# A change to a kernel

A Trainium2 kernel in raw Bass. Each change is traced through the code before it is run; then its result is given, and at the end why.

## The inputs

From the reference program:

~~~python
D_MODEL = 1024
BATCH = 1
SEQ = 512
DEPTH = 2
GRID_W = 64
CTX_LEN = 256
HEAD_DIM = 64
A_HEADS = D_MODEL // 128
A_KV_HEADS = A_HEADS // 4
A_GROUP = A_HEADS // A_KV_HEADS
B_HEADS = D_MODEL // 256
B_VDIM = 2 * HEAD_DIM
A_WIDTH = A_HEADS * HEAD_DIM
B_WIDTH = B_HEADS * B_VDIM
D_MIX = A_WIDTH + B_WIDTH
A_Q = A_HEADS * HEAD_DIM
A_KV = A_KV_HEADS * HEAD_DIM
B_QK = B_HEADS * 2 * HEAD_DIM
B_V = B_HEADS * B_VDIM
COL_SIZES = (A_Q, A_KV, A_KV, B_QK, B_QK, B_V)
D_IN = sum(COL_SIZES)
D_FF = ((8 * D_MODEL // 3 + 127) // 128) * 128
CONV_W = 3
Q_BLOCK = 128
ROPE_THETA = 10000.0
EPS = 1e-6
kernel_name = "hybrid_gqa_diffattn_convffn_dit"
_drawn_inputs = setup_inputs
def setup_inputs(seed: int = 0) -> dict:
    key = jax.random.key(seed)
    ks = jax.random.split(key, 24)
    f32 = jnp.float32
    nrm = lambda k, shape, s: jax.random.normal(k, shape, f32) * s
    return {
        "x": nrm(ks[0], (BATCH, SEQ, D_MODEL), 1.0),
        "c": nrm(ks[1], (BATCH, D_MODEL), 1.0),
        "ctx": nrm(ks[2], (BATCH, CTX_LEN, D_MODEL), 1.0),
        "c_ctx": nrm(ks[3], (D_MODEL,), 1.0),
        "w_ada": nrm(ks[4], (DEPTH, D_MODEL, 6 * D_MODEL), 0.3 * D_MODEL ** -0.5),
        "b_ada": nrm(ks[5], (DEPTH, 6 * D_MODEL), 0.02),
        "g_attn": 1.0 + nrm(ks[6], (DEPTH, D_MODEL), 0.02),
        "w_in": nrm(ks[7], (DEPTH, D_MODEL, D_IN), D_MODEL ** -0.5),
        "g_qa": 1.0 + nrm(ks[8], (DEPTH, HEAD_DIM), 0.02),
        "g_ka": 1.0 + nrm(ks[9], (DEPTH, HEAD_DIM), 0.02),
        "lam_q1": nrm(ks[10], (DEPTH, HEAD_DIM), 0.1),
        "lam_k1": nrm(ks[11], (DEPTH, HEAD_DIM), 0.1),
        "lam_q2": nrm(ks[12], (DEPTH, HEAD_DIM), 0.1),
        "lam_k2": nrm(ks[13], (DEPTH, HEAD_DIM), 0.1),
        "g_sub": 1.0 + nrm(ks[14], (DEPTH, B_VDIM), 0.02),
        "w_o": nrm(ks[15], (DEPTH, D_MIX, D_MODEL), D_MIX ** -0.5),
        "g_ffn": 1.0 + nrm(ks[16], (DEPTH, D_MODEL), 0.02),
        "w_up": nrm(ks[17], (DEPTH, D_MODEL, 2 * D_FF), D_MODEL ** -0.5),
        "conv_w": nrm(ks[18], (DEPTH, CONV_W, 2 * D_FF), CONV_W ** -0.5),
        "conv_b": nrm(ks[19], (DEPTH, 2 * D_FF), 0.02),
        "w_down": nrm(ks[20], (DEPTH, D_FF, D_MODEL), D_FF ** -0.5),
        "g_final": 1.0 + nrm(ks[21], (D_MODEL,), 0.02),
    }
def setup_inputs(seed=0):
    import zlib
    import numpy as np
    out = dict(_drawn_inputs(seed))
    spreads = {}
    factors = {'g_attn': 8.0,
     'g_qa': 8.0,
     'g_ka': 8.0,
     'lam_q1': 8.0,
     'lam_k1': 8.0,
     'lam_q2': 4.483,
     'lam_k2': 3.747,
     'g_sub': 8.0,
     'g_ffn': 8.0,
     'conv_b': 8.0,
     'g_final': 2.742}
    for name, (base, spread) in spreads.items():
        noise = np.random.default_rng([zlib.crc32(name.encode()), seed]).standard_normal(out[name].shape)
        drawn = base * np.exp(spread * noise) if base else spread * noise
        out[name] = __import__('jax').numpy.asarray(drawn.astype(out[name].dtype))
    for name, factor in factors.items():
        out[name] = (out[name] * factor).astype(out[name].dtype)
    return out
~~~

## The kernel

This version passes the check below. Parts that the changes do not touch are left out, as marked.

~~~python
import math
from contextlib import ExitStack
import concourse.bass as bass
from concourse import mybir
D = 1024
DEPTH = 2
SEQ, CTX = 512, 256
TOK = SEQ + CTX
GRID_W = 64
P = 128
HD = 64
KT = D // P
# ... lines 13 to 15 left out
SCALE = HD ** -0.5
N_ADA = 6 * KT
UNIT = 1024
PARTS = [8, 8, FF_TILES - 16]
IN_TILES = 3 * A_HEADS // 4 + 3 * B_HEADS
FIRST_TILES = 2
B_TILE = 6
HEAD_ROWS = 2 * (B_TILE - 1)
LAYER_UNITS = IN_TILES + KT + 2 * FF_TILES + len(PARTS) * KT
N_UNITS = DEPTH * LAYER_UNITS
RAW, RING = 2, 4
PROBS = 8
TURNS = 2
# ... lines 29 to 34 stand in the diff
STATS_AT, SPREAD_AT = 2, 4
MID_SLOTS = 12
LAM_INIT = [0.8 - 0.6 * math.exp(-0.3 * l) for l in range(DEPTH)]
S_IDENT, S_ONES = 0, 128
S_BADA = 256
S_GATTN = S_BADA + DEPTH * N_ADA
S_GFFN = S_GATTN + DEPTH * KT
S_GFIN = S_GFFN + DEPTH * KT
S_CONV = S_GFIN + KT
S_GSUB = S_CONV + DEPTH * 2 * FF_TILES * 4
S_GQ = S_GSUB + DEPTH
S_GK = S_GQ + DEPTH
S_SEL = S_GK + DEPTH
S_C = S_SEL + 5 * HEAD_ROWS
S_END = S_C + 2 * KT
# ... lines 50 to 91 left out
    for g, j, half in a_order:
# ... lines 93 to 98 left out
    for n, it in enumerate(items):
# ... lines 100 to 104 left out
    def spread(a, b, n):
        return [a + (b - a) * i / n for i in range(n)]
# ... lines 107 to 166 left out
        before = rope_free.get(u < 12)
# ... lines 168 to 389 left out
    for it in items:
# ... lines 391 to 415 left out
    first = [p for x in units[:FIRST_TILES] for p in x["P"]]
    if l > 0:
        first = [x["P"][g] for g in range(2) for x in units[:FIRST_TILES]]
# ... lines 419 to 430 left out
def backbone(nc, x_in, cc_in, small_in, lam_in, tab_in, sel_in, first_in, ada_in, w_in, out, x_spill):
# ... lines 432 to 438 left out
    KB = 1024
    R_X = base
    R_H = R_X + 32 * KB
    R_QKV = R_H + 48 * KB
    R_O = R_QKV + 54 * KB
    R_W = R_O + 24 * KB
    R_TAB = R_W + 40 * KB
    R_SMALL = R_TAB + 4 * KB
    at = [R_SMALL]
    def place(name, shape, dt, offset):
        return nc.alloc_sbuf_tensor_at(name, shape, dt, offset=offset)
# ... lines 450 to 481 left out
    c_bc = place("c_bc", [P, 2, D], f32, R_X + 24 * KB)
# ... lines 483 to 487 left out
    oh = place("oh", [P, KT, TOK], f32r, R_QKV)
    ol = place("ol", [P, KT, TOK], f32r, R_QKV + 24 * KB)
    a_hi = place("a_hi", [P, 8, TOK], f32r, R_QKV)
    a_lo = place("a_lo", [P, 8, TOK], f32r, R_QKV + 24 * KB)
    o_sb = place("o_sb", [P, KT, TOK], f32, R_O)
    conv_g = place("conv_g", [P, TOK], f32, R_O)
    conv_v = place("conv_v", [P, TOK], f32, R_O + 3 * KB)
# ... lines 495 to 501 stand in the diff
    junk_lead = place("junk_lead", [P, D], bf16, R_O + 16 * KB)
    ada_mid = place("ada_mid", [P, MID_SLOTS, D], f32, R_H)
    lamv = place("lamv", [P, DEPTH, 4, HD], f32, R_O)
    w_raw = place("w_raw", [P, RAW, UNIT], f32, R_W)
    w_hi = place("w_hi", [P, RING, UNIT], f32r, R_W + 8 * KB)
    w_lo = place("w_lo", [P, RING, UNIT], f32r, R_W + 24 * KB)
    tabs = place("tabs", [P, 2, SEQ], f32, R_TAB)
    sm = small("sm", [P, S_END])
    mod = small("mod", [P, 2, DEPTH * N_ADA])
    ada_sum = small("ada_sum", [P, 2, 4])
    gs1 = small("gs1", [P, 2, KT])
    gs2 = small("gs2", [P, 2, KT])
    silu_cols = small("silu_cols", [P, KT, 2])
# ... lines 515 to 525 left out
    n_sd = small("n_sd", [P, 24])
    n_r = small("n_r", [P, 24])
    assert at[0] <= nc.sbuf_usable_end, (at[0], nc.sbuf_usable_end)
    def ada_place(c, i=0):
        if isinstance(i, int) and c < 3 * KT:
            return ada_lead[c % 2], c_bc, junk_lead
        return ada_b[c % 2], c_bc, ada_junk
    def raw_of(y):
        return a_raw[y["u"]] if y["u"] < B_TILE else b_raw[y["u"] % 2]
    def halves_of(y):
        u = y["u"]
        if u == 0:
# ... lines 538 to 542 left out
    ident = sm[:, S_IDENT:S_IDENT + P]
    ones = sm[:, S_ONES:S_ONES + P]
    ctx = ExitStack()
    with ctx:
        ps = ctx.enter_context(nc.psum_tensor("ps", [P, 8, 512], f32))
        def sem(name):
            return ctx.enter_context(nc.semaphore(name))
        small_loaded = sem("small_loaded")
        x_loaded = sem("x_loaded")
# ... lines 552 to 558 stand in the diff
        first_ada_loaded = [sem(f"first_ada_loaded{i}") for i in range(FIRST_ADA // FIRST_GROUP)]
        ada_used = sem("ada_used")
        w_loaded = [sem("w_loaded0"), sem("w_loaded1")]
        w_hi_done = sem("w_hi_done")
        w_lo_done = sem("w_lo_done")
        unit_done = sem("unit_done")
        tail_done = sem("tail_done")
# ... lines 566 to 585 left out
        mid_loaded = [sem(f"mid_loaded{i}") for i in range((MID_END - MID_ADA) // ADA_GROUP)]
# ... lines 587 to 702 left out
        def _(sp):
            def load_unit(c, i=0, first=False):
                if not first:
                    sp.wait_ge(w_lo_done, 4 * i + (c - RAW + 1))
                sp.dma_start(w_raw[:, c % RAW, :], w_in[4 * i + c, :, :]).then_inc(w_loaded[c % RAW], 16)
            def load_ada(c, i=0, first=False):
                if not first:
                    sp.wait_ge(ada_used, 4 * i + (c - 1))
                sp.dma_start(ada_place(c, i)[0][:, :], ada_in[4 * i + c, :, :]).then_inc(ada_loaded[c % 2], 16)
            def load_c(dst=c_bc):
                sp.dma_start(dst[:, :, :].rearrange("p a k -> p (a k)"),
                             cc_in.partition_broadcast(P)).then_inc(c_loaded, 16)
            def units(a, b):
                for c, n, turns in unit_runs(a, b):
                    if turns > 1:
                        with sp.Fori(0, turns) as i:
                            for j in range(n):
                                load_unit(c + j, i)
                    else:
                        for j in range(n):
                            load_unit(c + j)
# ... lines 724 to 738 stand in the diff
                if l > 0:
                    sp.wait_ge(x_spilled, 16 * l)
                sp.wait_ge(proj_done, plans[l]["units"][0]["P"][-1]["no"])
                sp.dma_start(sel_rows[:, :, :].rearrange("p a b -> p (a b)"), sel_in).then_inc(sel_loaded, 16)
            a = FIRST_ADA
# ... lines 744 to 752 left out
            def load_mid(g):
                first = g * ADA_GROUP
                b = slice(first % MID_SLOTS, first % MID_SLOTS + ADA_GROUP)
                a = slice(MID_ADA + first, MID_ADA + first + ADA_GROUP)
                if first >= MID_SLOTS:
                    sp.wait_ge(ada_used, MID_ADA + first + ADA_GROUP - MID_SLOTS)
                sp.dma_start(ada_mid[:, b, :], ada_in[a, :, :].rearrange("a p k -> p a k")).then_inc(mid_loaded[g], 16)
# ... lines 760 to 794 left out
        def _(pool):
# ... lines 796 to 808 left out
            def mixing(plan):
                for x in plan["order"]["POOL"]:
                    if x["kind"] == "WL":
                        split_unit(x["c"])
                    elif x["kind"] == "R1":
# ... lines 814 to 818 left out
                        elif y["temps"]:
                            for done in scores_done:
                                pool.wait_ge(done, y["temps"]["no"])
# ... lines 822 to 829 left out
                    else:
# ... lines 831 to 834 left out
                            pool.wait_ge(probs_done, x["CB"]["no"])
                        buf = p_sb[:, it["slots"][x["lane"]], 0:k]
# ... lines 837 to 843 stand in the diff
                mixing(plans[l])
                units(wo_unit(l) + RING, min(unit0(l + 1) + RING, N_UNITS))
        @block.tensor
        def _(pe):
            def spread_stats(s, cols, pieces):
                for k, (bank, col) in enumerate(pieces):
                    r = n_r[:, cols + k:cols + k + 1].broadcast_to([P, P])
                    pe.wait_ge(scales_done, stat_index(s) + 1)
                    nc.tensor.matmul(ps[:, bank, col:col + P], r, ident, start=True, stop=True).then_inc(spread_done, 1)
            def first_norm_stats():
                pe.wait_ge(sqsum_done, KT)
                for t in range(n_tiles(norms[0])):
# ... lines 856 to 861 stand in the diff
                bank = stats_at(j, i)
                pe.wait_ge(sqsum_done, squares_base(j) + KT + i * TAIL)
                for n, t in enumerate(range(t0, t1, P)):
                    mm = nc.tensor.matmul(ps[:, bank, n:n + 1], sqsum[:, t:t + P], ones[:, 0:1],
                                          start=True, stop=True)
                mm.then_inc(ss_done, 1)
# ... lines 868 to 870 left out
            def tail_units(c, kn, moving, j):
                mh, ml = moving
                for i, (g, t0, t1) in enumerate(parts_of(j)):
                    for n in range(TAIL):
                        if i == 0:
                            pe.wait_ge(w_lo_done, c + n + 1)
                            pe.wait_ge(bank_read, evac_index(c + n) - 3)
                        for k in range(kn):
                            w = ((c + n) % RING, slice(k * P, (k + 1) * P))
                            mm = three(ps[:, bank_of(c + n) + i, 0:t1 - t0],
# ... lines 881 to 1061 left out
            def output_part(c, groups, ks, base):
                pe.wait_ge(w_lo_done, c + 1)
                for k in ks:
                    pe.wait_ge(o_lo_done, base + (k + 1) * len(groups))
                    for g, (t0, t1) in enumerate(groups):
                        col = slice(k * P, (k + 1) * P)
                        mm = three(ps[:, bank_of(c) + g, 0:t1 - t0], (w_hi[:, c % RING, col], w_lo[:, c % RING, col]),
# ... lines 1069 to 1071 left out
            def feature_unit(c, i, groups, kn, moving, wait_bank):
# ... lines 1073 to 1076 left out
                for g, (t0, t1) in enumerate(groups):
                    for k in range(kn):
                        col = slice(k * P, (k + 1) * P)
                        mm = three(ps[:, bank_of(c) + g, 0:t1 - t0], (w_hi[:, c % RING, col], w_lo[:, c % RING, col]),
                                   (mh[:, k, t0:t1], ml[:, k, t0:t1]), k == 0, k == kn - 1)
                mm.then_inc(unit_done, 1)
            def first_units(c, n, norm):
                for j in range(n):
                    pe.wait_ge(w_lo_done, c + j + 1)
                    pe.wait_ge(tail_read, TAIL * (norm - 1) + j + 1)
                for i, (g, t0, t1) in enumerate(parts_of(norm)):
# ... lines 1088 to 1090 left out
                    for k in range(KT):
                        pe.wait_ge(h_lo_done, h_no(norm, k, i) + 1)
                        for j in range(n):
                            w = ((c + j) % RING, slice(k * P, (k + 1) * P))
                            mm = three(part_out(norm, c + j, i),
                                       (w_hi[:, w[0], w[1]], w_lo[:, w[0], w[1]]),
                                       (h_hi[:, k, t0:t1], h_lo[:, k, t0:t1]), k == 0, k == KT - 1)
                            if k == KT - 1 and i == 1:
                                mm.then_inc(unit_done, 1)
                        if i == 0 and k == STATS_AT:
# ... lines 1101 to 1125 stand in the diff
                    for j in range(2):
                        if ks[0] == 0:
                            pe.wait_ge(w_lo_done, c + j + 1)
                            pe.wait_ge(bank_read, evac_index(c + j) - 3)
                        for g, (t0, t1) in enumerate(groups):
                            for k in ks:
                                w = ((c + j) % RING, slice(k * P, (k + 1) * P))
                                mm = three(ps[:, bank_of(c + j) + g, 0:t1 - t0],
                                           (w_hi[:, w[0], w[1]], w_lo[:, w[0], w[1]]),
                                           (a_hi[:, k, t0:t1], a_lo[:, k, t0:t1]), k == 0, k == n - 1)
                        if ks[0] > 0:
                            mm.then_inc(unit_done, 1)
            pe.wait_ge(small_loaded, 32)
            for l in range(DEPTH):
# ... lines 1140 to 1146 stand in the diff
                first = wo_unit(l)
                for j in range(2):
                    output_part(first + j, groups, range(4, KT), sub_oh[l])
                for j in range(2, RING):
                    feature_unit(first + j, 0, groups, KT, (oh, ol), False)
                tail_units(first + RING, KT, (oh, ol), 2 * l + 1)
# ... lines 1153 to 1173 left out
        def _(act):
            A = nc.scalar.activation
            step = Steps(act, act_step)
            def unit_hi(c, i=0):
                if c >= RING:
                    wait_unit(act, c - RING, i)
                act.wait_ge(w_loaded[c % RAW], 32 * i + 16 * (c // RAW + 1))
                A(w_hi[:, c % RING, :], w_raw[:, c % RAW, :], ACT.Copy).then_inc(w_hi_done, 1)
            def stats_sd(s, at, cols, width):
# ... lines 1183 to 1186 left out
                bank, src, dst = at
# ... lines 1188 to 1190 left out
            def part_sd(j, i):
                _, t0, t1 = parts_of(j)[i]
                stats_sd(("norm", j, i), (stats_at(j, i), 0, t0 // P), (t1 - t0) // P, D)
            def part_hi(j, i, k):
                l = j // 2
                sh = 0 if j % 2 == 0 else 3 * KT
                g, t0, t1 = parts_of(j)[i]
# ... lines 1198 to 1212 stand in the diff
            def tail_hi(c, j):
                final = j == len(norms) - 1
                def unit_and_square(n):
                    if c + n + RING < N_UNITS:
                        unit_hi(c + n + RING)
# ... lines 1218 to 1239 left out
            def sqrt_table():
                A(act_scrap[:, :], sm[:, 0:1], ACT.Sqrt)
# ... lines 1242 to 1249 left out
            def mixing(plan):
# ... lines 1251 to 1338 left out
                def output(x):
                    it, n = x["it"], x["it"]["cols"]
                    act.wait_ge(pv_done, x["V"]["no"])
                    if it["kind"] == "A":
                        r = slice(HD * (it["j"] % 2), HD * (it["j"] % 2) + HD)
                        dst = o_sb[r, it["j"] // 2:it["j"] // 2 + 3:2, it["t0"]:it["t1"]]
# ... lines 1345 to 1351 left out
                for x in plan["order"]["ACT"]:
# ... lines 1353 to 1355 left out
                    elif kind == "SD":
                        act.wait_ge(head_ss_done, last_no(plan["ST"]))
                        src = ps[0:HEAD_ROWS, 4:6, :].rearrange("p a b -> p (a b)")[:, 0:TOK]
                        A(head_r[:, :], src, ACT.Sqrt, bias=eps[0:HEAD_ROWS, :], scale=1.0 / HD).then_inc(head_sd_done, 1)
# ... lines 1360 to 1371 left out
                    else:
                        output(x)
# ... lines 1374 to 1387 stand in the diff
            for l in range(DEPTH):
                groups = token_groups(l)
                T = groups[-1][1]
# ... lines 1391 to 1398 left out
                def output_hi(k):
                    for g, (t0, t1) in enumerate(groups):
                        A(oh[:, k, t0:t1], o_sb[:, k, t0:t1], ACT.Copy).then_inc(o_hi_done, 1)
                sqrt_table()
                act.wait_ge(o_copied, last_item["OC"]["no"])
                for b in range(B_HEADS):
                    if b >= 2:
                        act.wait_ge(ss_done, 1 + (B_HEADS + 4) * l + b - 1)
                    A(osq[:, b % 2, 0:T], o_sb[:, 4 + b, 0:T], ACT.Square).then_inc(osq_done, 1)
                    if b >= 1:
                        output_hi(b - 1)
                output_hi(B_HEADS - 1)
                stats_sd(("sub", l, 0), (5, 0, 0), B_HEADS * n_tiles(groups), B_HEADS * 32)
                for k in range(4, KT):
                    act.wait_ge(o_normed, sub_sq[l] + k - 3)
                    output_hi(k)
                if l == 0:
                    act.wait_ge(c_loaded, 32)
                    A(c_bc[:, :, :], c_bc[:, :, :], ACT.Silu).then_inc(c_ready, 1)
                    sqrt_table()
                for d in range(KT - TAIL):
                    act.wait_ge(bank_read, evac_index(wo_unit(l) + d) + 1)
                    unit_hi(wo_unit(l) + d + RING)
                    square_x(d, 2 * l + 1, 0, T, squares_base(2 * l + 1) + d)
                tail_hi(wo_unit(l) + KT - TAIL, 2 * l + 1)
                for part, n in enumerate(PARTS):
                    pair0 = l * FF_TILES + sum(PARTS[:part])
                    A(act_scrap[:, :], sm[:, 0:1], ACT.Silu)
                    def pairs(i, s=0, part=part, pair0=pair0, groups=groups, T=T, l=l):
                        for half in range(2 * s, 2 * s + 2):
                            for gv, buf in enumerate((conv_g, conv_v)):
# ... lines 1430 to 1432 left out
                                act.wait_ge(a_lo_done, 2 * i + (pair0 + half + 1))
                                for g, (t0, t1) in enumerate(groups):
                                    ins = A(buf[:, t0:t1], tile_out(l, c, g), ACT.Identity,
                                            bias=sm[:, bass.ds(8 * i + (wcol + 3), 1)],
                                            scale=sm[:, bass.ds(8 * i + (wcol + 1), 1)])
                                ins.then_inc(conv_started, 1)
                                unit_hi(c + RING, i)
                            act.wait_ge(bank_read, 4 * i + (evac_index(up_unit(l, part) + 2 * half) + 1))
                            A(conv_g[:, 0:T], conv_g[:, 0:T], ACT.Silu).then_inc(silu_done, 1)
                            act.wait_ge(prod_done, 2 * i + (pair0 + half + 1))
# ... lines 1443 to 1466 left out
        def _(dve):
            V = nc.vector
            step = Steps(dve, dve_step)
            def ada_tile(c, streams, i, dst):
                buf, silu_c, junk = ada_place(c, i)
                if isinstance(i, int) and MID_ADA <= c < MID_END:
                    dve.wait_ge(mid_loaded[(c - MID_ADA) // ADA_GROUP], 16)
# ... lines 1474 to 1478 left out
                if not isinstance(i, int) or c > 0:
                    dve.wait_ge(ada_used, 4 * i + c)
                for s in range(streams):
                    ins = V.tensor_tensor_reduce(junk[:, :], w, silu_c[:, s, :], 1.0, 0.0, ALU.mult, ALU.add,
                                                 dst(s))
                    if s == streams - 1:
                        ins.then_inc(ada_used, 1)
                    else:
                        step(ins)
            def ada_straight(a, b, streams=2):
                for c in range(a, b):
                    ada_tile(c, streams, 0, lambda s: mod[:, s, c:c + 1])
            def add_bias(a, b, streams=2):
                dve.wait_ge(ada_used, b)
                for s in range(streams):
                    step(V.tensor_tensor(mod[:, s, a:b], mod[:, s, a:b], sm[:, S_BADA + a:S_BADA + b], ALU.add))
# ... lines 1495 to 1504 stand in the diff
                                                sm[:, gain:gain + KT], ALU.add, ALU.mult))
            def stats_scales(s, at, cols):
                dve.wait_ge(sd_done, stat_index(s) + 1)
                V.reciprocal(n_r[:, at:at + cols], n_sd[:, at:at + cols]).then_inc(scales_done, 1)
            def add_squares(d, t0, t1, n):
                dve.wait_ge(sq_done, n + 1)
                if d > 0:
                    dve.wait_ge(sqsum_done, n)
                    V.tensor_tensor(sqsum[:, t0:t1], sqsum[:, t0:t1], sqt[:, n % 2, t0:t1], ALU.add).then_inc(sqsum_done, 1)
# ... lines 1514 to 1525 left out
            def part_scaled(j, i, k):
                g, t0, t1 = parts_of(j)[i]
                if j == len(norms) - 1:
                    scale, dst, done = sm[:, S_GFIN + k:S_GFIN + k + 1], y_sb[:, k, t0:t1], y_done
                else:
                    gs = gs1 if j % 2 == 0 else gs2
                    scale, dst, done = gs[:, g, k:k + 1], ht[:, k % 2, t0:t1], ht_done
                    if k >= 2:
                        dve.wait_ge(h_lo_done, h_no(j, k - 2, i) + 1)
                V.scalar_tensor_tensor(dst, x_sb[:, k, t0:t1], scale, ps[:, spread_at(j, i), 0:t1 - t0],
                                       ALU.mult, ALU.mult).then_inc(done, 1)
            def part_lo(j, i, k):
                g, t0, t1 = parts_of(j)[i]
                l = j // 2
                sh = 0 if j % 2 == 0 else 3 * KT
                dve.wait_ge(h_hi_done, h_no(j, k, i) + 1)
                V.scalar_tensor_tensor(h_lo[:, k, t0:t1], ht[:, k % 2, t0:t1], mod[:, g, l * N_ADA + sh + k:l * N_ADA + sh + k + 1],
# ... lines 1543 to 1549 stand in the diff
                    for i in range(2):
                        part_scaled(0, i, k)
                    if k >= 1:
# ... lines 1553 to 1556 left out
            def tail(c, gate, j):
                l = (j - 1) // 2
                final = j == len(norms) - 1
                def update_part(i, n):
# ... lines 1561 to 1567 left out
                    V.scalar_tensor_tensor(xs, ps[:, bank_of(c + n) + i, 0:t1 - t0],
                                           mod[:, g, l * N_ADA + gate + d:l * N_ADA + gate + d + 1],
                                           xs, ALU.mult, ALU.add).then_inc(bank_read if i else tail_read, 1)
# ... lines 1571 to 1605 left out
            def mixing(plan):
# ... lines 1607 to 1680 left out
                def output_add(x):
# ... lines 1682 to 1684 left out
                    dst = o_sb[r, it["j"] // 2:it["j"] // 2 + 3:2, it["t0"]:it["t1"]]
                    V.tensor_tensor(dst, ps[HD:P, 6, 0:n].rearrange("p (m t) -> p m t", m=2), dst, ALU.add) \
                        .then_inc(o_added, 1)
                for x in plan["order"]["DVE"]:
# ... lines 1689 to 1713 left out
                        turned_lo(x)
                    else:
# ... lines 1716 to 1721 stand in the diff
                    step(V.tensor_tensor_reduce(ht[:, 0, 0:HD],
                                                lamv[:, l, 2 * n, :], lamv[:, l, 2 * n + 1, :], 1.0, 0.0,
                                                ALU.mult, ALU.add, lamw[:, 2 * l + n:2 * l + n + 1]))
            V.tensor_scalar(gsub[:, 0:1], sm[:, S_GSUB:S_GSUB + 1], 1.0 - LAM_INIT[0], None, ALU.mult) \
# ... lines 1726 to 1731 stand in the diff
                                     ALU.subtract))
                step(V.tensor_scalar(nlam[:, l:l + 1], nlam[:, l:l + 1], -LAM_INIT[l], None, ALU.add))
# ... lines 1734 to 1736 left out
            for l in range(DEPTH):
                groups = token_groups(l)
                T = groups[-1][1]
# ... lines 1740 to 1742 left out
                def o_lo(k):
                    for g, (t0, t1) in enumerate(groups):
                        dve.wait_ge(o_hi_done, sub_oh[l] + k * len(groups) + g + 1)
                        V.tensor_tensor(ol[:, k, t0:t1], o_sb[:, k, t0:t1], oh[:, k, t0:t1].bitcast(f32),
                                        ALU.subtract).then_inc(o_lo_done, 1)
                for k in range(4):
                    o_lo(k)
                stats_scales(s, 0, B_HEADS * nt)
                for b in range(B_HEADS):
                    dve.wait_ge(spread_done, stat_base(s) + (b + 1) * nt)
                    for g, (t0, t1) in enumerate(groups):
                        ins = V.scalar_tensor_tensor(o_sb[:, 4 + b, t0:t1], o_sb[:, 4 + b, t0:t1], gsub[:, l:l + 1],
                                                     ps[:, 6 + g, 0:t1 - t0], ALU.mult, ALU.mult)
                    ins.then_inc(o_normed, 1)
# ... lines 1757 to 1759 left out
                def update(c, gate, x_col):
                    wait_unit(dve, c)
                    for g, (t0, t1) in enumerate(groups):
                        xs = x_sb[:, x_col, t0:t1]
                        ins = V.scalar_tensor_tensor(xs, ps[:, bank_of(c) + g, 0:t1 - t0],
                                                     mod[:, g, l * N_ADA + gate + x_col:l * N_ADA + gate + x_col + 1],
                                                     xs, ALU.mult, ALU.add)
                    ins.then_inc(bank_read, 1)
                dve.wait_ge(x_loaded, 16 * (l + 2))
                if l == 0:
                    add_bias(2 * KT, 3 * KT)
                for d in range(KT - TAIL):
                    update(wo_unit(l) + d, 2 * KT, d)
                    add_squares(d, 0, T, squares_base(2 * l + 1) + d)
                    if l == 0:
                        if d == 0:
                            dve.wait_ge(c_ready, 2)
                        ada_straight(MID_ADA + 4 * d, MID_ADA + 4 * d + 4)
                if l == 0:
                    add_bias(3 * KT, 5 * KT)
                    norm_gains(gs2, 4 * KT, S_GFFN)
                tail(wo_unit(l) + KT - TAIL, 2 * KT, 2 * l + 1)
                for part, n in enumerate(PARTS):
                    pair0 = l * FF_TILES + sum(PARTS[:part])
                    ada0 = 5 * KT + 2 * sum(PARTS[:part]) + (KT if part else 0)
                    def pairs(i, s=0, part=part, pair0=pair0, l=l, groups=groups, T=T, ada0=ada0):
                        for half in range(2 * s, 2 * s + 2):
                            for gv, buf in enumerate((conv_g, conv_v)):
                                c = up_unit(l, part) + 2 * half + gv
                                wcol = S_CONV + (l * 2 * FF_TILES + gv * FF_TILES + sum(PARTS[:part]) + half) * 4
                                dve.wait_ge(conv_started, 4 * i + (2 * (pair0 + half) + gv + 1))
                                for tap in range(2):
                                    w = wcol + 2 * tap
                                    for g, (t0, t1) in enumerate(groups):
                                        dst = buf[:, t0 + 1:t1] if tap == 0 else buf[:, t0:t1 - 1]
                                        n_ = t1 - t0
                                        whole = tile_out(l, c, g)
                                        src = whole[:, 0:n_ - 1] if tap == 0 else whole[:, 1:n_]
                                        ins = V.scalar_tensor_tensor(dst, src, sm[:, bass.ds(8 * i + w, 1)], dst,
# ... lines 1799 to 1801 left out
                                    if tap == 0:
                                        step.wait()
# ... lines 1804 to 1870 left out
    sm = np.zeros((P, S_END), f)
# ... lines 1872 to 1892 left out
    n_first = FIRST_ADA // FIRST_GROUP
    first = np.asarray(w_ada)[0][:, :FIRST_ADA * P].reshape(KT, P, n_first, FIRST_GROUP * P)
    first = np.ascontiguousarray(first.transpose(2, 1, 0, 3).reshape(n_first, P, -1))
# ... lines 1896 to 1907 left out
        for part, n in enumerate(PARTS):
# ... lines 1909 to 1923 left out
~~~

## The check

Each version is built for the chip and then run in the instruction-level simulator with its race detector on. The run must end, and the outputs must be finite and agree with the reference within bounds. A version can fail by a data race, a semaphore race, a deadlock, NaN or inf, wrong values, a read of memory that it has not written, or a refusal by the build. The simulator fills memory that was never written with NaN and refuses most reads of bytes that still belong to an earlier tile. The race detector takes semaphore waits and drains, with what follows from them, as order. Queue order serves between TensorE's matmuls and transposes, except in the row-tile case below; on another engine it does not order a compute instruction's write after an earlier compute instruction's read, whatever the distance. It also counts as data races, when nothing orders them, two engines on one PSUM bank and 32-partition quadrant, reads included; two matmuls from different row tiles of one tiling mode into one bank and quadrant; and two Pool instructions in which different Q7 cores both read or both write the same 16 partitions, the cores being counted from each operand's start partition. A wait on an engine's compute instruction covers its earlier compute instructions. Most reads of SBUF or PSUM bytes last written under another tensor's name are refused, padding included.

## Change 1, to the kernel above

~~~diff
--- before.py
+++ after.py
@@ -29,6 +29,10 @@
 K_STEP = {0: 2, 1: 4}
 FIRST_ADA = 2 * KT
 FIRST_GROUP = 4
+PIECE = 1024
+PIECES = FIRST_GROUP * D // PIECE
+N_PIECES = FIRST_ADA // FIRST_GROUP * PIECES
+HI_RING = 3
 ADA_GROUP = 2
 MID_ADA, MID_END = 3 * KT, 5 * KT
 TAIL = 4
@@ -495,7 +499,10 @@
     sqt = place("sqt", [P, 2, TOK], f32, R_O)
     ht = place("ht", [P, 2, TOK], f32, R_O + 6 * KB)
     ada_first = place("ada_first", [P, FIRST_ADA, D], f32, R_H)
-    mod_row = place("mod_row", [2, FIRST_ADA * P], f32, R_QKV + 20 * KB)
+    first_lo = place("first_lo", [P, FIRST_ADA, D], f32r, R_H)
+    first_hi = place("first_hi", [P, HI_RING, PIECE], f32r, R_QKV + 36 * KB)
+    silu_wide = place("silu_wide", [P, KT, P], f32r, R_QKV + 16 * KB)
+    mod_row = place("mod_row", [4, FIRST_ADA * P], f32, R_QKV + 20 * KB)
     ada_b = [place(f"ada_b{i}", [P, D], f32, R_O + (14 + 4 * i) * KB) for i in range(2)]
     ada_junk = place("ada_junk", [P, D], bf16, R_O + 12 * KB)
     ada_lead = [place(f"ada_lead{i}", [P, D], f32, R_QKV + (28 + 4 * i) * KB) for i in range(2)]
@@ -552,7 +559,12 @@
         c_loaded = sem("c_loaded")
         c_ready = sem("c_ready")
         silu_cols_done = sem("silu_cols_done")
-        mod_row_done = sem("mod_row_done")
+        silu_cleared = sem("silu_cleared")
+        silu_hi_done = sem("silu_hi_done")
+        silu_lo_done = sem("silu_lo_done")
+        first_hi_done = sem("first_hi_done")
+        first_lo_done = sem("first_lo_done")
+        first_used = sem("first_used")
         mod_row_copied = sem("mod_row_copied")
         first_mod_done = sem("first_mod_done")
         ada_loaded = [sem("ada_loaded0"), sem("ada_loaded1")]
@@ -724,15 +736,17 @@
             sp.dma_start(sm[:, :], small_in).then_inc(small_loaded, 16)
             sp.dma_start(lamv[:, :, :, :].rearrange("p l a k -> p (l a k)"), lam_in).then_inc(small_loaded, 16)
             sp.dma_start(x_sb[:, :, :], x_in).then_inc(x_loaded, 16)
-            for n in range(RAW):
-                load_unit(n, first=True)
             n_first = FIRST_ADA // FIRST_GROUP
             for g in range(n_first):
-                if g == n_first - 1:
-                    for n in range(RAW, RING):
-                        load_unit(n)
-                sp.dma_start(ada_first[:, g * FIRST_GROUP:(g + 1) * FIRST_GROUP, :].rearrange("p a k -> p (a k)"),
-                             first_in[g, :, :]).then_inc(first_ada_loaded[g], 16)
+                if g == n_first - 2:
+                    for n in range(RAW):
+                        load_unit(n, first=True)
+                dst = ada_first[:, g * FIRST_GROUP:(g + 1) * FIRST_GROUP, :].rearrange("p a k -> p (a k)")
+                for h in range(2):
+                    half = slice(h * FIRST_GROUP * D // 2, (h + 1) * FIRST_GROUP * D // 2)
+                    sp.dma_start(dst[:, half], first_in[g, :, half]).then_inc(first_ada_loaded[g], 16)
+            for n in range(RAW, RING):
+                load_unit(n)
             load_c()
             sp.dma_start(tabs[:, :, :], tab_in).then_inc(tab_loaded, 16)
             def load_sel(l):
@@ -837,7 +851,8 @@
                         r = x["r"]
                         nc.gpsimd.tensor_tensor(buf, buf, ri[:, r:r + 1].broadcast_to([P, k]),
                                                 ALU.mult).then_inc(scaled_done, 1)
-            for n in range(RING):
+            pool.wait_ge(w_lo_done, RAW)
+            for n in range(RAW, RING):
                 split_unit(n)
             pool.wait_ge(tab_loaded, 16)
             for l in range(DEPTH):
@@ -856,6 +871,7 @@
                     mm = nc.tensor.matmul(ps[:, 5, t:t + 1], sqsum[:, t * P:(t + 1) * P], ones[:, 0:1],
                                           start=True, stop=True)
                 mm.then_inc(ss_done, 1)
+            def first_norm_spread():
                 spread_stats(("norm", 0, 0), 0, [(6 + t // 4, (t % 4) * P) for t in range(n_tiles(norms[0]))])
             def part_stats(j, i):
                 _, t0, t1 = parts_of(j)[i]
@@ -1101,25 +1117,34 @@
                             part_stats(norm, 1)
                         if i == 0 and k == SPREAD_AT:
                             part_spread(norm, 1)
-            def first_modulation():
-                pe.wait_ge(silu_cols_done, 1)
+            def first_modulation(spread):
+                pe.wait_ge(silu_lo_done, 1)
                 width = FIRST_GROUP * P
                 def columns(g):
                     pe.wait_ge(mod_row_copied, g + 1)
                     for c in range(g * FIRST_GROUP, (g + 1) * FIRST_GROUP):
-                        mm = nc.tensor.transpose(ps[:, 4, 2 * c:2 * c + 2], mod_row[:, c * P:(c + 1) * P],
-                                                 ident[0:2, 0:2])
+                        mm = nc.tensor.transpose(ps[:, 4, 4 * c:4 * c + 4], mod_row[:, c * P:(c + 1) * P],
+                                                 ident[0:4, 0:4])
                     mm.then_inc(first_mod_done, 1)
-                for g in range(FIRST_ADA // FIRST_GROUP):
-                    pe.wait_ge(first_ada_loaded[g], 16)
-                    w = ada_first[:, g * FIRST_GROUP:(g + 1) * FIRST_GROUP, :].rearrange("p a k -> p (a k)")
-                    for k in range(KT):
-                        mm = nc.tensor.matmul(ps[0:2, g, 0:width], silu_cols[:, k, :],
-                                              w[:, k * width:(k + 1) * width], start=k == 0, stop=k == KT - 1)
-                    mm.then_inc(mod_row_done, 1)
-                    if g:
-                        columns(g - 1)
-                columns(g)
+                n_first = FIRST_ADA // FIRST_GROUP
+                for g in range(n_first):
+                    w = first_lo[:, g * FIRST_GROUP:(g + 1) * FIRST_GROUP, :].rearrange("p a k -> p (a k)")
+                    for p in range(PIECES):
+                        q = g * PIECES + p
+                        pe.wait_ge(first_lo_done, q + 1)
+                        for k in range(p * KT // PIECES, (p + 1) * KT // PIECES):
+                            at = k * width - p * PIECE
+                            nc.tensor.matmul(ps[:, g, 0:width], silu_wide[:, k, :],
+                                             first_hi[:, q % HI_RING, at:at + width], start=k == 0, stop=False)
+                            mm = nc.tensor.matmul(ps[:, g, 0:width], silu_wide[:, k, :],
+                                                  w[:, k * width:(k + 1) * width], start=False, stop=k == KT - 1)
+                        mm.then_inc(first_used, 1)
+                    if g == 0:
+                        spread()
+                    if g >= 2:
+                        columns(g - 2)
+                for g in range(n_first - 2, n_first):
+                    columns(g)
             def down_start(c, groups, n, pair_end):
                 for ks in (range(n - 2), range(n - 2, n)):
                     pe.wait_ge(a_lo_done, pair_end - n + ks[-1] + 1)
@@ -1140,7 +1165,7 @@
                 groups = token_groups(l)
                 if l == 0:
                     first_norm_stats()
-                    first_modulation()
+                    first_modulation(first_norm_spread)
                 first_tiles(l)
                 mixing(plans[l])
                 sub_stats(l)
@@ -1198,15 +1223,34 @@
                 act.wait_ge(ht_done, h_no(j, k, i) + 1)
                 A(h_hi[:, k, t0:t1], ht[:, k % 2, t0:t1], ACT.Identity,
                   bias=mod[:, g, l * N_ADA + sh + k:l * N_ADA + sh + k + 1]).then_inc(h_hi_done, 1)
+            def piece_hi(q):
+                g, p = divmod(q, PIECES)
+                act.wait_ge(first_ada_loaded[g], 16 * (2 * p // PIECES + 1))
+                if q >= HI_RING:
+                    act.wait_ge(first_used, q - HI_RING + 1)
+                w = ada_first[:, g * FIRST_GROUP:(g + 1) * FIRST_GROUP, :].rearrange("p a k -> p (a k)")
+                A(first_hi[:, q % HI_RING, :], w[:, p * PIECE:(p + 1) * PIECE], ACT.Copy).then_inc(first_hi_done, 1)
+            def copy_row(g):
+                act.wait_ge(first_used, (g + 1) * PIECES)
+                width = FIRST_GROUP * P
+                A(mod_row[:, g * width:(g + 1) * width], ps[0:4, g, 0:width], ACT.Copy).then_inc(mod_row_copied, 1)
+            def first_pieces(g):
+                for p in range(PIECES):
+                    piece_hi(g * PIECES + p)
             def first_norm_hi():
+                first_pieces(0)
                 stats_sd(("norm", 0, 0), (5, 0, 0), n_tiles(norms[0]), D)
+                first_pieces(1)
+                for n in range(RAW):
+                    unit_hi(n)
+                first_pieces(2)
+                copy_row(0)
+                copy_row(1)
+                first_pieces(3)
+                copy_row(2)
+                copy_row(3)
                 for n in range(RAW, RING):
                     unit_hi(n)
-                for g in range(FIRST_ADA // FIRST_GROUP):
-                    act.wait_ge(mod_row_done, g + 1)
-                    width = FIRST_GROUP * P
-                    A(mod_row[:, g * width:(g + 1) * width], ps[0:2, g, 0:width], ACT.Copy) \
-                        .then_inc(mod_row_copied, 1)
                 for k in range(KT):
                     for i in range(2):
                         part_hi(0, i, k)
@@ -1374,14 +1418,15 @@
             act.wait_ge(small_loaded, 32)
             A(silu_cols[:, :, :].rearrange("p k s -> p (k s)"), sm[:, S_C:S_C + 2 * KT], ACT.Silu) \
                 .then_inc(silu_cols_done, 1)
+            act.wait_ge(silu_cleared, 1)
+            act.wait_ge(silu_cols_done, 1)
+            A(silu_wide[:, :, 0:2], silu_cols[:, :, :], ACT.Copy).then_inc(silu_hi_done, 1)
             act.wait_ge(lam_sum, 1)
             A(lamw[:, :], lamw[:, :], ACT.Exp).then_inc(lam_exp, 1)
             sqrt_table()
             act.wait_ge(x_loaded, 16)
             for d in range(KT):
                 square_x(d, 0, 0, TOK, d)
-            for n in range(RAW):
-                unit_hi(n)
             first_norm_hi()
             act.wait_ge(c_loaded, 16)
             A(c_bc[:, :, :], c_bc[:, :, :], ACT.Silu).then_inc(c_ready, 1)
@@ -1495,10 +1540,25 @@
             def first_modulation():
                 dve.wait_ge(first_mod_done, FIRST_ADA // FIRST_GROUP)
                 for s in range(2):
-                    src = ps[:, 4, 0:2 * FIRST_ADA].rearrange("p (c s) -> p c s", s=2)[:, :, s]
-                    step(V.tensor_tensor(mod[:, s, 0:FIRST_ADA], src, sm[:, S_BADA:S_BADA + FIRST_ADA], ALU.add))
+                    src = ps[:, 4, 0:4 * FIRST_ADA].rearrange("p (c s) -> p c s", s=4)
+                    step(V.tensor_tensor(mod[:, s, 0:FIRST_ADA], src[:, :, s], sm[:, S_BADA:S_BADA + FIRST_ADA], ALU.add))
+                    step(V.tensor_tensor(mod[:, s, 0:FIRST_ADA], src[:, :, s + 2], mod[:, s, 0:FIRST_ADA], ALU.add))
                 V.memset(zero[:, :], 0.0).then_inc(ada_used, FIRST_ADA)
                 norm_gains(gs1, KT, S_GATTN)
+            def first_pieces_lo(g):
+                for p in range(PIECES):
+                    q = g * PIECES + p
+                    dve.wait_ge(first_hi_done, q + 1)
+                    part = slice(p * PIECE, (p + 1) * PIECE)
+                    raw, lo = (t[:, g * FIRST_GROUP:(g + 1) * FIRST_GROUP, :].rearrange("p a k -> p (a k)")[:, part]
+                               for t in (ada_first, first_lo))
+                    V.tensor_tensor(lo, raw, first_hi[:, q % HI_RING, :].bitcast(f32), ALU.subtract) \
+                        .then_inc(first_lo_done, 1)
+            def first_units_lo():
+                for c in range(RAW):
+                    dve.wait_ge(w_hi_done, c + 1)
+                    V.tensor_tensor(w_lo[:, c, :], w_raw[:, c, :], w_hi[:, c, :].bitcast(f32), ALU.subtract) \
+                        .then_inc(w_lo_done, 1)
             def norm_gains(gs, scale_at, gain, streams=2):
                 for s in range(streams):
                     step(V.scalar_tensor_tensor(gs[:, s, :], mod[:, s, scale_at:scale_at + KT], 1.0,
@@ -1543,7 +1603,12 @@
                                        h_hi[:, k, t0:t1].bitcast(f32), ALU.add, ALU.subtract).then_inc(h_lo_done, 1)
             def first_norm():
                 s = ("norm", 0, 0)
+                first_pieces_lo(0)
                 stats_scales(s, 0, n_tiles(norms[0]))
+                first_pieces_lo(1)
+                first_units_lo()
+                first_pieces_lo(2)
+                first_pieces_lo(3)
                 first_modulation()
                 dve.wait_ge(spread_done, stat_base(s) + stat_tiles(s))
                 for k in range(KT):
@@ -1716,6 +1781,7 @@
                         output_add(x)
             step.mark(V.memset(eps[:, :], EPS))
             V.memset(zero[:, :], 0.0).then_inc(a_lo_done, 1)
+            V.memset(silu_wide[:, :, :].bitcast(f32), 0.0).then_inc(silu_cleared, 1)
             dve.wait_ge(small_loaded, 32)
             for l in range(DEPTH):
                 for n in range(2):
@@ -1726,6 +1792,9 @@
                 .then_inc(lam_sum, 1)
             step(V.tensor_scalar(gsub[:, 1:2], sm[:, S_GSUB + 1:S_GSUB + 2], 1.0 - LAM_INIT[1], None, ALU.mult))
             step(V.tensor_scalar(gq_scaled[:, :], sm[:, S_GQ:S_GQ + DEPTH], SCALE, None, ALU.mult))
+            dve.wait_ge(silu_hi_done, 1)
+            V.tensor_tensor(silu_wide[:, :, 2:4], silu_cols[:, :, :], silu_wide[:, :, 0:2].bitcast(f32), ALU.subtract) \
+                .then_inc(silu_lo_done, 1)
             dve.wait_ge(lam_exp, 1)
             for l in range(DEPTH):
                 step(V.tensor_tensor(nlam[:, l:l + 1], lamw[:, 2 * l + 1:2 * l + 2], lamw[:, 2 * l:2 * l + 1],
~~~

### Trace

1. Hunks in order.
- Constants: PIECE 1024, PIECES = 4·1024/1024 = 4, N_PIECES 16, HI_RING 3.
- Buffers: `first_lo` lies over `ada_first` at R_H; `first_hi` at R_QKV+36K; `silu_wide` at +16K; `mod_row` grows to 4 rows.
- Semaphores: `mod_row_done` goes; six new ones appear.
- SP: each group of `ada_first` is loaded as two DMAs on one `first_ada_loaded[g]`; unit loads move.
- Pool: splits only units 2 and 3, behind `w_lo_done >= 2`.
- PE: the spread becomes a separate function; `first_modulation` uses hi/lo matmuls into banks 0 to 3 and transposes into bank 4.
- ACT: `piece_hi`, `copy_row`, a new `first_norm_hi` order, `silu_wide[:, :, 0:2]`.
- DVE: two adds per stream in the modulation, `first_pieces_lo`, `first_units_lo`, a memset and a subtract for `silu_wide`.

2. New space. `silu_wide` is 8·128·4 = 4 KB, 16K to 20K. `mod_row` is 2048·4 = 8 KB, 20K to 28K. `ada_lead` is 28K to 36K. `first_hi` is 3·1024·4 = 12 KB, 36K to 48K. These four are disjoint and inside the 54 KB region. What else lies there early is partly left out, so nothing further can be drawn from it.

3. `silu_wide`: who writes all 128 columns before PE reads them? DVE `memset` increments `silu_cleared`. ACT waits for that and for `silu_cols_done`, writes columns 0:2 and increments `silu_hi_done`. DVE waits for it and writes 2:4 with `silu_lo_done`. PE has `pe.wait_ge(silu_lo_done, 1)`, and a wait on a DVE instruction covers the earlier memset. Columns 4:128 are zeros, so the 128 output rows are finite. This chain is complete.

4. Could the start-up deadlock? ACT issues the copy of `silu_hi_done` before `act.wait_ge(lam_sum, 1)`; DVE issues the `lam_sum` producer before waiting for `silu_hi_done`, and `lam_exp` after. ACT needs only `silu_cleared`, the second DVE memset's successor. No cycle.

5. Ring `first_hi`. q=0,1,2 go straight to slots 0,1,2. q=3 waits `first_used >= 1`. PE at q=0 waits `first_lo_done >= 1`, which DVE gives after `first_hi_done >= 1`. So a reuse of slot 0 follows PE's read, and through PE's wait DVE's read too. q=8 waits for 6, q=15 for 13. Each wait names PE work on pieces already split.

6. `first_lo` over `ada_first`: DVE reads raw piece q and writes lo piece q in the same bytes. ACT's read of the raw piece is ordered by `first_hi_done`. PE reads `first_lo`, written under that name. No later instruction reads `ada_first` for that piece. The in-place subtract has identical addressing on both sides, so no shifted overlap arises.

7. PE, ACT and DVE order through the groups. ACT: pieces 0 to 3, `stats_sd`, pieces 4 to 7, units 0 and 1, pieces 8 to 11, rows 0 and 1, pieces 12 to 15, rows 2 and 3. DVE: lo 0 to 3, scales, lo 4 to 7, units lo, lo 8 to 15. PE: group 0, spread (waits `scales_done`), group 1, group 2, columns(0), group 3, columns(1), then columns 2 and 3. `copy_row(0)` waits `first_used >= 4`, `copy_row(1)` 8, `copy_row(2)` 12, `copy_row(3)` 16. columns(0) at g=2 needs row 0, which ACT copies once piece 11 is written and PE has finished four pieces. Nothing waits on a later item of its own chain.

8. Banks. Group g accumulates in bank g with `start` at k=0 only and `stop` at k=7; ACT reads bank g after its last piece. Bank 4 gets transposes at columns 4c, at most 63; DVE reads it after `first_mod_done >= 4`. Statistics stay in 5, spreads in 6 and 7. Is any bank shared while open? Banks 0 to 3 are each owned by one group, so no.

9. Values. Rows 0 and 1 are silu hi for two streams, rows 2 and 3 silu lo, each against w_hi plus w_lo. DVE adds `src[:, :, s]`, bias, then `src[:, :, s + 2]`, with `step` after each. This sums all four products, and k·512 − p·1024 gives at = 0 or 512. The numbers agree.

10. Unit loads. SP issues n=0,1 at g = 2, and n=2,3 after the loop with `w_lo_done >= 1` and `>= 2`. DVE's `first_units_lo` gives 1 and 2; Pool waits for 2 before adding its own, so two engines' increments of `w_lo_done` are ordered. ACT hi 2 waits `w_loaded[0] >= 32`, after `w_raw[0]` was consumed. SP at that point waits on nothing that needs its own later loads, since groups 0 to 3 are all issued first.

11. `first_ada_loaded[g]`. SP runs `for h in range(2)` and issues
`sp.dma_start(dst[:, half], first_in[g, :, half]).then_inc(first_ada_loaded[g], 16)` twice with nothing between. ACT waits `16 * (2 * p // PIECES + 1)`: p=0 gives 16, p=1 gives 16, p=2 gives 32, p=3 gives 32. Does value 16 mean that the first half has landed? The Trainium skill's DMA page says a DMA's increment of 16 is made of separate +1s from engines that finish independently, that completion is not FIFO per issuing engine, and that with two DMAs in flight on one semaphore the later one's early completions can fill the count. So for g=0, eight from h=0 and eight from h=1 reach 16, while part of bytes 0 to 8 KB per partition is unwritten.

12. Does anything order the two DMAs? Between h=0 and h=1 SP has no wait. For g=0 and p=0 ACT's only other wait is absent, since q=0 < HI_RING. The wait of 16 can therefore be met by either DMA's increments. The 32 waits are sound alone. Elsewhere the printed partial waits are separated: `load_unit` on a parity waits for `w_lo_done` once first loads are past, `mid_loaded` has one semaphore per group, and `small_loaded` is awaited only at its total of 32. The new line has no such separation.

13. Weighing. Rings, banks, sums and unit order close. The shared count in steps 11 and 12 does not, and it exists on every schedule, since both DMAs are issued without a wait and ACT waits for 16. The same place also leaves piece 0's bytes unordered with the first DMA, but the nature of the fault is a wait that different increments can meet. The forecast is a semaphore race on `first_ada_loaded[0]`.

Verdict before the run: it fails with a semaphore race (chance of passing: 6 in 100).

### Result

The version failed with a semaphore race.

~~~text
SemaphoreRace: Activation (I-10097) waits for semaphore $115 first_ada_loaded0 >= 16, which can be met by SP (I-165) (incremented it to 16) and also by SP (I-166) (incremented it to 32): on hardware the wait may pass after either.
~~~

## Trying a fix

Step 11 already finds this, and step 12 shows nothing separates the two loads. In the message, I-10097 is `piece_hi`'s wait for 16; I-165 and I-166 are the halves of group 0. A repair can give each half its own count, keeping the early start.

~~~diff
--- before.py
+++ after.py
@@ -569,5 +569,5 @@
         first_mod_done = sem("first_mod_done")
         ada_loaded = [sem("ada_loaded0"), sem("ada_loaded1")]
-        first_ada_loaded = [sem(f"first_ada_loaded{i}") for i in range(FIRST_ADA // FIRST_GROUP)]
+        first_ada_loaded = [sem(f"first_ada_loaded{i}") for i in range(2 * FIRST_ADA // FIRST_GROUP)]
         ada_used = sem("ada_used")
         w_loaded = [sem("w_loaded0"), sem("w_loaded1")]
@@ -745,5 +745,5 @@
                 for h in range(2):
                     half = slice(h * FIRST_GROUP * D // 2, (h + 1) * FIRST_GROUP * D // 2)
-                    sp.dma_start(dst[:, half], first_in[g, :, half]).then_inc(first_ada_loaded[g], 16)
+                    sp.dma_start(dst[:, half], first_in[g, :, half]).then_inc(first_ada_loaded[2 * g + h], 16)
             for n in range(RAW, RING):
                 load_unit(n)
@@ -1226,5 +1226,5 @@
             def piece_hi(q):
                 g, p = divmod(q, PIECES)
-                act.wait_ge(first_ada_loaded[g], 16 * (2 * p // PIECES + 1))
+                act.wait_ge(first_ada_loaded[2 * g + 2 * p // PIECES], 16)
                 if q >= HI_RING:
                     act.wait_ge(first_used, q - HI_RING + 1)
~~~

Eight semaphores serve eight loads, each raised once to 16. Pieces 0 and 1 of a group index 2g, pieces 2 and 3 index 2g + 1, so every wait covers exactly the half it reads, in all four groups. Four more semaphores must fit among the 256 on the core, of which some are reserved, and some users of the reused SBUF space are left out. The rings and chains in steps 5 and 7 close, so a pass is likely. Chance of passing: 83 in 100.

The patched version passed the check.

The run confirms the separate counts; the patched version passed the check and was not run on a chip. The patch cures the fault: each half has its own semaphore, and each wait asks for that half's full 16. It gives up no overlap and no part of the change, at the price of four more semaphores. The printed lines show no other place to mend.

## Why change 1 failed

The deciding rule is the check's semaphore-race rule: a wait must not be one that increments ordered neither after it nor after those it counted can meet. The Trainium skill's DMA page gives the hardware ground. Before the change, one DMA per group used each semaphore, and PE waited for its full 16.

A chip could read stale bytes here too: the page tells of two DMAs sharing a semaphore, where the wait passed early and stale bytes were read on trn2. This kernel on a chip: not run.

The trace in hindsight. Steps 11 and 12 decided it, and both hold: the first compares the wait with the shared count, the second looks for a wait between the two issues and finds none.

The recounts hold: q = 8 waits for 6 and q = 15 for 13, transposes end at column 63, each half is 8 KB per partition, and six semaphores are new.

The patched version leaves the buffers, hi/lo arithmetic, row copies and unit loads of steps 2 to 10 as they were, and it passed, so the check found no fault in them. Step 2 leaves early users of that region to left-out lines, and the pass covers them too. The trace names no second, separate fault, and none showed.

To carry over. When one DMA is split into several that share a semaphore, check every wait below the total: unless the later DMA is ordered after that wait, or after the completion of the DMAs that the wait counts, a partial count does not show which of them landed.
